# A change to a kernel

A Trainium2 kernel in raw Bass. Each change is traced through the code before it is run; then its result is given, and at the end why.

## The inputs

From the reference program:

~~~python
D_MODEL = 1024
BATCH = 1
SEQ = 512
DEPTH = 2
RET_HEADS = 4
RET_DK = 128
RET_DV = 128
FOX_HEADS = 8
FOX_DH = 64
D_FF = 2816
CHUNK = 128
Q_BLOCK = 128
ROPE_BASE = 10000.0
EPS = 1e-6
RET_QK = RET_HEADS * RET_DK
RET_V = RET_HEADS * RET_DV
FOX_W = FOX_HEADS * FOX_DH
IN_SPLITS = (RET_QK, RET_QK, RET_V, RET_V, FOX_W, FOX_W, FOX_W, FOX_HEADS, D_MODEL, D_MODEL)
IN_COLS = sum(IN_SPLITS)
BLOCK = 128
NORM_EPS = 1e-6
SWA_WINDOW = 128
SWA_HEADS = 4
SWA_KV_HEADS = 2
SWA_HEAD_DIM = 64
CONV_WIDTH = 256
CONV_K = 3
MLA_HEADS = 4
MLA_Q_RANK = 256
MLA_KV_RANK = 128
MLA_NOPE_DIM = 64
MLA_ROPE_DIM = 32
MLA_V_DIM = 64
ROPE_THETA = 10000.0
SB_HEADS = 4
SB_HEAD_DIM = 64
GROUP_WIDTH = 256
N_GROUPS = 4
D_MIX = GROUP_WIDTH * N_GROUPS
A_Q = SWA_HEADS * SWA_HEAD_DIM
A_KV = SWA_KV_HEADS * SWA_HEAD_DIM
SB_W = SB_HEADS * SB_HEAD_DIM
D_IN = int(sum(IN_SIZES))
SPLIT_IDX = [int(v) for v in np.cumsum(IN_SIZES)[:-1]]
_drawn_inputs = setup_inputs
def setup_inputs(seed=0):
    out = dict(first_inputs(seed))
    for name, value in second_inputs(seed + 1).items():
        if name != "x":
            out[name + "_2"] = value
    return out
def setup_inputs(seed=0):
    import zlib
    import numpy as np
    out = dict(_drawn_inputs(seed))
    spreads = {}
    factors = {'ret_norm': 3.362,
     'norm_ffn2': 2.733,
     'attn_sinks_2': 8.0,
     'conv_b_2': 8.0,
     'mla_q_norm_2': 5.922,
     'mla_kv_norm_2': 3.596}
    for name, (base, spread) in spreads.items():
        noise = np.random.default_rng([zlib.crc32(name.encode()), seed]).standard_normal(out[name].shape)
        drawn = base * np.exp(spread * noise) if base else spread * noise
        out[name] = __import__('jax').numpy.asarray(drawn.astype(out[name].dtype))
    for name, factor in factors.items():
        out[name] = (out[name] * factor).astype(out[name].dtype)
    return out
~~~

## The kernel

This version passes the check below. Parts that the changes do not touch are left out, as marked.

~~~python
from contextlib import ExitStack
import numpy as np
import concourse.bass as bass
import concourse.mybir as mybir
F32 = mybir.dt.float32
F32R = mybir.dt.float32r
I32 = mybir.dt.int32
BF16 = mybir.dt.bfloat16
ALU = mybir.AluOpType
ACT = mybir.ActivationFunctionType
AX_X = mybir.AxisListType.X
P = 128
D, S, DEPTH, F = 1024, 512, 2, 2816
KD = D // P
TT = S // P
KF = F // P
RH, RDK = 4, 128
FH, FDH = 8, 64
# ... lines 19 to 41 left out
PLAINS = (6, 4, 4, 4)
SEVENS = tuple(KF - n for n in PLAINS)
PLAIN_AT = tuple(sum(PLAINS[:f]) for f in range(2 * DEPTH))
SEVEN_AT = tuple(sum(SEVENS[:f]) for f in range(2 * DEPTH))
U_FIRST, U_RING = 4, 10
XN_AT = KF - KD
FFN_IN = 2 * KF
# ... lines 49 to 106 left out
class Steps:
    def __init__(self, sem, *names, started=0):
        self.sem, self.names, self.n, self.started = sem, names, len(names), started
    def at(self, round_, name):
        return self.sem, round_ * self.n + (self.names.index(name) + 1 + self.started)
    def before(self, round_):
        return self.sem, round_ * self.n + self.started
def build(nc, stream, x_in, vec, const, mask, decay, rope, ff_w, pos, rows, out):
    ctx = ExitStack()
    with ctx:
# ... lines 117 to 120 left out
        def sem(name):
            return ctx.enter_context(nc.semaphore(name))
        psum = ctx.enter_context(nc.psum_tensor("bank", [P, 8 * S], F32))
        bank = [psum[:, i * S:(i + 1) * S] for i in range(8)]
# ... lines 125 to 192 left out
        MOVING = {name: (four_tiles(urh, 2 * i), four_tiles(url, 2 * i))
                  for i, name in enumerate(("B11", "B21", "B22", "T1", "T2"))}
        MOVING["T3"], MOVING["T4"] = ((four_tiles(xh, i), four_tiles(xl, i)) for i in (0, 2))
# ... lines 196 to 333 left out
        hn = sb("hn", [P, 2, D], F32, out_mem)
        yg = sb("yg", [P, 2, S], F32, out_mem)
        gstd = sb("gstd", [P, 4, TT], F32, out_mem)
        ginv = sb("ginv", [P, 4, TT], F32, out_mem)
        zsum = sb("zsum", [P, 2, TT], F32, out_mem)
        zrest, zstd, zinv, xsum, xstd, xinv = (sb(name, [P, TT], F32, out_mem)
                                               for name in ("zrest", "zstd", "zinv", "xsum", "xstd", "xinv"))
        gap("ygh", 352, out_mem)
        ygh = sb("ygh", [P, KD, S], F32R, out_mem)
        ygl = sb("ygl", [P, KD, S], F32R, out_mem)
        out_mem.close()
        hyb.close()
        raw_in = [sem(f"raw_in{i}") for i in range(RAW_SLOTS)]
        split_hi, split_lo = sem("split_hi_act"), sem("split_lo_dve")
        panel_done = sem("panel_done")
        x_part = [sem(f"x_part{i}") for i in range(X_PARTS)]
        vec_in, const_in, pos_in = sem("vec_in"), sem("const_in"), sem("pos_in")
        mask_in = sem("mask_in")
        tab_in = sem("tab_in")
        memsets = sem("memsets")
        mask_set = sem("mask_set")
        stored = sem("stored")
        half_tile = sem("half_tile_dve")
        resid = Steps(sem("residual_dve"), "X")
        prep = Steps(sem("prep_dve"), "XH", "XL")
        acc = Steps(sem("squares_dve"), "ACC")
        warm_set = sem("warm_set_dve")
        start_h = sem("start_operand_act")
        prep_sq = Steps(sem("prep_act"), "SQ")
        gains_set = sem("both_gains_dve")
        fin_sq = Steps(sem("final_squares_act"), "SQ")
        fin_acc = Steps(sem("final_squares_dve"), "ACC")
        fin_sd = Steps(sem("final_act"), "S2")
        fin_r = Steps(sem("final_dve"), "R1", "A", "B", "R2")
        fin_x = Steps(sem("final_x_dve"), "X")
        chain_col_pe = Steps(sem("chain_col_pe"), "COL")
        chain_bc_pe = Steps(sem("chain_bc_pe"), "BC")
        chain_sd = Steps(sem("chain_act"), "SD")
        chain = Steps(sem("chain_dve"), "RC", "H", "L", "DH", "DG", "RB")
        fin = Steps(sem("ffn_in_dve"), "A", "B", "U")
        fin_act = Steps(sem("ffn_in_act"), "SILU")
# ... lines 375 to 384 stand in the diff
        hidden = Steps(sem("hidden_dve"), "U")
        u_hi, u_lo = Steps(sem("hidden_hi_act"), "H"), Steps(sem("hidden_lo_dve"), "L")
        fout = Steps(sem("ffn_out_pe"), *range(KD))
        tm = Steps(sem("tm_dve"), *[f"RV{i}" for i in range(TT)], *[f"FV{i}" for i in range(TT)])
        ffs = Steps(sem("forget_dve"), "H", "L", "Z", "ZB", "LF", "C", "CH", "CL0", "CL1")
        ffs_pe = Steps(sem("forget_pe"), "FF")
        ffs_act = Steps(sem("forget_act"), "ABS", "EXP", "LN")
        rg = Steps(sem("rg_dve"), "T", started=1)
        rg_act = Steps(sem("rg_act"), "S", started=1)
        ret_sc, ret_pv, ret_tr = (Steps(sem(f"ret_{k}_pe"), "P") for k in ("scores", "values", "turned"))
        ret = Steps(sem("ret_dve"), "Q", "QC", "QS", "QR", "K", "KC", "KS", "KR", "G0", "P0", "P1", "P2", "P3", "G1")
        ret_end = Steps(ret.sem, "Q", "QC", "QS", "QR", "K", "KC", "KS", "KR", "P0", "P1", "P2", "P3", "G0", "G1")
        ret_n = Steps(sem("ret_norm_dve"), "RC", "N0", "N1", "N2", "N3")
        ret_y = Steps(sem("ret_out_dve"), "Y", "YL")
        ret_sw = Steps(sem("ret_swap_act"), "Q0", "Q1", "K0", "K1")
        ret_sq = Steps(sem("ret_norm_act"), "S0", "S1", "S2", "S3", "SD")
        ret_h = Steps(sem("ret_out_act"), "YH")
        fx_set = sem("fox_set_dve")
        fx_s = [Steps(sem(f"fox_scores_{e}_pe"), "P") for e in "ab"]
        fx_v = Steps(sem("fox_values_pe"), "P")
        fx_t = [Steps(sem(f"fox_turned_{e}_pe"), "T0", "T1", "T2") for e in "ab"]
        fx_q = Steps(sem("fox_qk_dve"), "Q", "K")
        fx_p = Steps(sem("fox_rest_dve"), "QA", "QB", "CA", "CB", "KA", "KB")
        fx_r = Steps(sem("fox_qk_act"), "QA", "QB", "RA", "RB", "KA", "GA", "KB", "GB")
        fx_m = [Steps(sem(f"fox_max_{e}_dve"), "M", "N") for e in "ab"]
        fx_n = [Steps(sem(f"fox_normed_{e}_dve"), "R1", "R0", "N") for e in "ab"]
        fx_o = [Steps(sem(f"fox_turned_{e}_dve"), "E") for e in "ab"]
        fx_l = Steps(sem("fox_out_dve"), "YL")
        fx_x = [Steps(sem(f"fox_exp_{e}_act"), "X1", "X0") for e in "ab"]
        fx_c = [Steps(sem(f"fox_turned_{e}_act"), "E0", "E2") for e in "ab"]
        fx_h = Steps(sem("fox_out_act"), "YH")
        mrg_d = Steps(sem("merge_dve"), "G", "R", "F", "M", "L")
        mrg_a = Steps(sem("merge_act"), "SR", "SF", "MH")
        trig = Steps(sem("trig_dve"), "F", "A", *[f"{w}{i}" for w in "sc" for i in range(7)])
        trig_act = Steps(sem("trig_act"), "SIN0", "SIN1", "COS")
        pj = Steps(sem("proj_dve"), "T0", "T1", "T2", "T3", "Q0", "Q1", "KV", "AK", "A0", "A1", "D0", "D1", "E0", "E1")
        lat_pe = Steps(sem("latent_pe"), "COL", "BC")
        lat = Steps(sem("latent_dve"), "SUM", "I", "H", "L", "QH", "GQ", "KH", "GK", "N0", "N1", "L0", "NK", "L1", "LK")
        lat_act = Steps(sem("latent_act"), "S0", "S1", "SK", "DQ", "DK", "H0", "H1", "HK")
        mla = Steps(sem("mla_q_dve"), "Z", "KC", "KM", "KR", *[f"{w}{h}" for h in range(MH) for w in "CSR"])
        mla_act = Steps(sem("mla_q_act"), "KV", "KW", *[f"{w}{h}" for h in range(MH) for w in "PVW"])
# ... lines 426 to 433 left out
        mla_pe = Steps(sem("mla_turned_probs_pe"), "T0", "T1", "T2")
# ... lines 435 to 439 left out
        swa_hi = Steps(sem("swa_operands_act"), "K", "Q0", "Q1")
        swa_lo = Steps(sem("swa_operands_dve"), "K", "Q0", "Q1")
        stick_hi = Steps(sem("stick_operands_act"), "Q0", "K0", "Q1", "K1")
        stick_lo = Steps(sem("stick_operands_dve"), "Q0", "K0", "Q1", "K1")
# ... lines 444 to 446 left out
        swa_pe = Steps(sem("swa_turned_probs_pe"), "T0", "T1")
# ... lines 448 to 454 left out
        sb_keep = Steps(sem("stick_log_dve"), "S0", "S1", "K0", "S2", "K1", "K2")
# ... lines 456 to 460 left out
        gn_pe = Steps(sem("group_pe"), "COL", "T0", "T1", "T2", "BC")
        gn = Steps(sem("group_dve"), "SUM", "I0", "C", "N0", "N1", "I1", "N2", "DG", "B0", "B1")
        gn_act = Steps(sem("group_act"), "S1", "Q0", "Q1", "S0", "D0", "S2", "D1")
# ... lines 464 to 472 left out
        out_pe = Steps(sem("out_pe"), "T0", "T1", "T2")
        out_sq = Steps(sem("out_squares_act"), "H", "Q0", "Q1", "Q2", "Q3")
# ... lines 475 to 506 left out
        def place(name, q):
            b = 4 * (1 - q)
            at = {"Q4": b * S, "Q3": b * S + HALF, "Q7": (b + 1) * S, "Q5": (b + 1) * S + HALF,
                  "Q2": (b + 2) * S, "Q6": (b + 2) * S + HALF, "Q1": 7 * S + q * HALF}[name]
# ... lines 511 to 516 left out
        def block_at(base, name, c):
            s, half = {"A11": (0, 0), "A22": (0, 1), "S3": (1, 0), "S1": (1, 1), "A12": (2, c % 2),
                       "S2": (3, 0), "S4": (3, 1)}[name]
            return (base + s).slot, slice(half * BLOCK, (half + 1) * BLOCK)
        def pair_of(i, c):
            return c if i is None else i * 2 + c
        def panel_at(base, i, c):
            return base + 2 * c if i is None else (base + 2 * c).fours(i)
        def s31_in(f, i, c):
            return sum_add[c % 2], (SEVEN_AT[f] // 2 + c // 2 + 1 + (0 if i is None else i)) * 16
# ... lines 527 to 565 left out
        def _(gp):
            starts = [At(l * (LAYER1 // SLOTS), a) for l in range(DEPTH) for a in (0, AT_FFN2)]
            def load(f, c):
                at = starts[f] + 2 * (PLAINS[f] + c)
                if c >= 2:
                    gp.wait_ge(*w_lo.at(SEVEN_AT[f] + c - 2, "S31"))
# ... lines 572 to 576 left out
            def add(f, c):
                at = starts[f] + 2 * (PLAINS[f] + c) + 1
                gp.wait_ge(sum_load, (SEVEN_AT[f] + c + 1) * 16)
                gp.dma_start(s31[:, c % 2, :, :], twice(stream[at.done(0)][:, 0:BLOCK]), accum_op=ALU.add)\
                  .then_inc(sum_add[c % 2], 16)
            for f in range(2 * DEPTH):
                load(f, 0)
                for c in range(SEVENS[f]):
                    add(f, c)
                    if c < SEVENS[f] - 1:
                        load(f, c + 1)
        @block.tensor
        def _(pe):
# ... lines 590 to 631 left out
                            if first and j == 0:
                                x_ready(n, k)
                            for side, o in enumerate((a, b)):
                                last = mm3(o[:], ((at + half).slot, unit(side * 4 + i)), xh[:, k, :], xl[:, k, :],
                                           k == 0, k == KD - 1)
                        last.then_inc(panel_done, 1)
                        if first and j == late:
                            if half == 1:
                                chain_bc(n, 7)
                            else:
                                if late:
                                    pe.wait_ge(const_in, 16)
                                chain_col(n, 6)
                for j in range(PLAINS[f]):
                    pair(j, idx + 2 * j, PLAIN_AT[f] + j, j < 2 + late)
            def ffn_seven(f, idx):
                base = idx + 2 * PLAINS[f]
                def product(q, name, c, weights, moving):
                    s, cols = block_at(base, weights, c)
                    h, l = MOVING[moving]
                    o = psum[:, place(name, q)]
                    for k in range(4):
                        w = slice(cols.start + k * P, cols.start + (k + 1) * P)
                        pe.matmul(o, wh[:, s, w], h[:, k, :], start=k == 0, stop=False)
                        pe.matmul(o, wh[:, s, w], l[:, k, :], start=False, stop=False)
                        last = pe.matmul(o, wl[:, s, w], h[:, k, :], start=False, stop=k == 3)
                    return last
                def pair(i, c):
                    at, q, start = panel_at(base, i, c), c % 2, i is None and c == 0
                    def r(back=0):
                        return pair_of(i, c - back) + SEVEN_AT[f]
                    panel_ready(at)
                    if start:
                        pe.wait_ge(*nx.at(f, "L22"))
                    elif i is not None or c >= 2:
                        pe.wait_ge(*parts.at(r(2), "Q1"))
                    product(q, "Q1", c, "A11", "B11").then_inc(seven_pe.sem, 1)
                    if start:
                        pe.wait_ge(*nx.at(f, "LT4"))
                    elif i is None and c == 1:
                        pe.wait_ge(*fin.at(PLAIN_AT[f] + PLAINS[f] - 1, "B"))
# ... lines 673 to 686 stand in the diff
                    pair(i, 2)
                    pair(i, 3)
            def ffn_out(f, idx):
                ob = [bank[i] for i in (4, 5, 6, 7, 0, 1, 2, 3)]
                for kt in range(KT_MAJOR):
                    at = idx + kt
                    panel_ready(at)
                    pe.wait_ge(*u_lo.at(f * KF + kt, "L"))
                    h, l = u_place(kt)
                    if kt == 0:
                        pe.wait_ge(*parts.at(SEVEN_AT[f] + SEVENS[f] - 1, "Q1"))
                        pe.wait_ge(*added.at(SEVEN_AT[f] + SEVENS[f] - 2, "D"))
                    for d in range(KD):
                        if kt == 0 and d == 4:
                            pe.wait_ge(*added.at(SEVEN_AT[f] + SEVENS[f] - 1, "D"))
                        last = mm3(ob[d][:], (at.slot, unit(d)), h, l, kt == 0, False)
                    last.then_inc(panel_done, 1)
                rest = KF - KT_MAJOR
                pe.wait_ge(*u_lo.at(f * KF + KF - 1, "L"))
                for u in range(KD * rest):
                    p, d, kt = u // UNITS, u // rest, KT_MAJOR + u % rest
                    if u % UNITS == 0:
                        panel_ready(idx + KT_MAJOR + p)
                    h, l = u_place(kt)
                    last = mm3(ob[d][:], ((idx + KT_MAJOR + p).slot, unit(u % UNITS)), h, l, False, kt == KF - 1)
                    if u % UNITS == UNITS - 1:
                        last.then_inc(panel_done, 1)
                    elif kt == KF - 1:
                        last.then_inc(fout.sem, 1)
            def token_major(idx, banks, cols, ready=None, after_panel=None):
                for p in range(KD // 2):
                    panel_ready(idx + p)
                    for kk in range(2):
                        k = 2 * p + kk
                        if ready:
                            ready(k)
                        for t in range(TT):
                            o = bank[banks[t]][:, 0:cols]
                            w = slice(kk * S, kk * S + cols)
                            tok = slice(t * P, (t + 1) * P)
# ... lines 727 to 846 left out
            def merge(l, idx):
# ... lines 848 to 861 left out
                end = l * (FH // 2) + FH // 2 - 1
                for q in range(2):
# ... lines 864 to 867 left out
                    branch(f, slot, FH // 2, RH, yfh, yfl, None if q else lambda: pe.wait_ge(*fx_l.at(end, "YL")))\
# ... lines 869 to 959 left out
            def stick_after(m, h):
                it = m * BH + h
                for i in range(TT):
# ... lines 963 to 966 left out
                    for j in range(i, TT) if i else (0, 1, 3, 2):
# ... lines 968 to 972 left out
                        for part in (sph, spo):
                            pe.matmul(o[:, c + (j - i) * P:c + S - i * P], tri, part[:, at:at + n],
                                      start=j == i and part is sph, stop=False)
# ... lines 976 to 998 left out
            def hybrid(m):
                q0 = At(0, SECOND + m * LAYER2)
                def turn_x(batch):
                    if m or batch is None:
# ... lines 1003 to 1033 left out
                pe.wait_ge(*pj.at(m, "T3"))
# ... lines 1035 to 1054 left out
                pe.wait_ge(*pj.at(m, "Q1"))
# ... lines 1056 to 1217 left out
                for t, tiles, turned in ((0, first, None), (1, first, None), (0, rest, 2), (1, rest, None),
                                         (2, first, 3), (2, rest, None), (3, first, None), (3, rest, None)):
                    pe.wait_ge(*next_lo.at(t, "AB"[tiles is rest]))
# ... lines 1221 to 1271 left out
        def _(act):
# ... lines 1273 to 1292 left out
            def ffn_in(f, idx):
                late = f == 0
                base = idx + 2 * PLAINS[f]
                def r(i, c):
                    return pair_of(i, c) + SEVEN_AT[f]
                def high_a(i, c):
                    at = panel_at(base, i, c)
                    act.wait_ge(raw_in[at.raw], at.landed())
                    act.wait_ge(panel_done, base.done(-3) if i is None and c == 0 else at.done(-1))
                    act.activation(wh[:, base.slot, :], raw[:, at.raw, :], ACT.Copy).then_inc(split_hi, 1)
                def high_a12(i, c):
                    at = panel_at(base, i, c) + 1
                    act.wait_ge(raw_in[at.raw], at.landed())
                    act.wait_ge(panel_done, base.done(-1) if i is None and c < 2 else at.done(-3))
                    s, cols = block_at(base, "A12", c)
                    act.activation(wh[:, s, cols], raw[:, at.raw, BLOCK:PANEL], ACT.Copy).then_inc(split_hi, 1)
                def high_s24(i, c):
                    act.wait_ge(split_lo, panel_at(base, i, c).done(2))
                    if i is None and c == 0:
                        act.wait_ge(panel_done, base.done(0))
                    else:
                        act.wait_ge(*seven_pe.at(r(i, c - 1), "Q3"))
                    act.activation(wh[:, (base + 3).slot, :], s24[:].rearrange("p a b -> p (a b)"), ACT.Copy).then_inc(w_hi.sem, 1)
                def high_s31(i, c):
                    act.wait_ge(*s31_in(f, i, c))
                    if i is None and c == 0:
                        act.wait_ge(panel_done, base.done(-2))
                    else:
                        act.wait_ge(*seven_pe.at(r(i, c - 1), "Q5"))
                    act.activation(wh[:, (base + 1).slot, :], s31[:, c % 2, :, :].rearrange("p a b -> p (a b)"), ACT.Copy)                       .then_inc(w_hi.sem, 1)
                def first_copy(i, c):
                    act.wait_ge(*seven_pe.at(r(i, c), "Q1"))
                    if i is not None or c >= 2:
                        act.wait_ge(*added.at(r(i, c - 2), "A"))
                    act.activation(first_out[:, c % 2, :], psum[:, place("Q1", c % 2)], ACT.Copy).then_inc(parts.sem, 1)
                def gate(i, c):
                    act.wait_ge(*added.at(r(i, c), "C"))
                    g = gate_w2[:, c % 2, 0:2, :]
                    act.activation(g, g, ACT.Silu).then_inc(gated.sem, 1)
                def silu(j):
                    act.wait_ge(*fin.at(PLAIN_AT[f] + j, "A"))
                    act.activation(ta, ta, ACT.Silu).then_inc(fin_act.sem, 1)
                def moving_high(name, src, ready):
                    act.wait_ge(*nx.at(f, ready))
                    if name in ("T3", "T4"):
# ... lines 1338 to 1351 stand in the diff
                    silu(0)
                    high(idx + 6)
                    moving_high("B11", XN[0, 0], "N7")
                    high(idx + 7)
                    silu(1)
                    moving_high("B21", XN[1, 0], "N7")
                    moving_high("B22", XN[1, 1], "N7")
                    moving_high("T1", XN[0, 0], "T1")
                    silu(2)
                    moving_high("T2", XN[1, 1], "T2")
                    high_a(None, 0)
# ... lines 1363 to 1369 stand in the diff
                        high(idx + 4)
                        high(idx + 5)
                    silu(0)
                    silu(1)
                    high(idx + 6)
                    moving_high("B11", XN[0, 0], "N7")
                    high(idx + 7)
                    moving_high("B21", XN[1, 0], "N7")
                    moving_high("B22", XN[1, 1], "N7")
                    silu(2)
                    high(idx + 8)
                    moving_high("T1", XN[0, 0], "T1")
                    moving_high("T2", XN[1, 1], "T2")
                    high(idx + 9)
                    silu(3)
                    high(idx + 10)
                    high(idx + 11)
                    high_a(None, 0)
                    silu(4)
# ... lines 1389 to 1395 stand in the diff
                with act.Fori(0, SEVENS[f] // 2 - 2) as i:
                    step(i, 2)
                    step(i, 3)
                out0, end = idx + FFN_IN, SEVENS[f] - 1
                step(None, end - 1)
                step(None, end)
                act.wait_ge(panel_done, out0.done(-1))
                high(out0)
                for kt in range(U_FIRST):
                    hidden_high(f, out0, kt)
                act.wait_ge(*seven_pe.at(r(None, end), "Q5"))
                high(out0 + 1)
                gate(None, end)
                high(out0 + 2)
            def hidden_high(f, idx, kt):
                if kt >= PLAINS[f]:
                    act.wait_ge(*hidden.at(SEVEN_AT[f] + kt - PLAINS[f], "U"))
                else:
                    act.wait_ge(*fin.at(PLAIN_AT[f] + kt, "U"))
# ... lines 1415 to 1421 stand in the diff
            def ffn_out(f, n, idx):
                for kt in range(KT_MAJOR):
                    high(idx + kt + LEAD)
                    for later in hidden_ahead(kt):
                        hidden_high(f, idx, later)
                    if f == 0 and kt == 13:
                        rotations()
                squares(n, lambda d: [high(idx + KT_MAJOR + p + LEAD) for p in rest_done(d)])
            def ret_out(it, h):
                act.wait_ge(*ret_y.at(it, "Y"))
                act.activation(yrh[:, h, :], y32[:], ACT.Copy).then_inc(ret_h.sem, 1)
            def retention(l, idx):
                def head(h, first):
                    it = l * RH + h
                    at = idx.fours(h)
                    for src, name in ((tq, "Q"), (tk, "K")):
                        high(at + (LEAD if name == "Q" else 1 + LEAD))
                        act.wait_ge(*ret.at(it, name))
                        if name == "K":
                            act.wait_ge(*ret.at(it, "QS"))
                        act.activation(sw[0:64, :], src[64:128, :], ACT.Copy).then_inc(ret_sw.sem, 1)
                        act.activation(sw[64:128, :], src[0:64, :], ACT.Copy).then_inc(ret_sw.sem, 1)
                        if name == "Q" and not first:
                            ret_out(it - 1, h - 1)
                    high(at + 2 + LEAD)
                    high(at + 3 + LEAD)
                    act.wait_ge(*ret_pv.at(it, "P"))
                    for t in range(TT):
                        act.activation(sw[:, t * P:(t + 1) * P], bank[4][:, t * P:(t + 1) * P], ACT.Square,
                                       accum_out=hsum[:, t:t + 1]).then_inc(ret_sq.sem, 1)
                    act.wait_ge(*ret_sq.at(it, "S3"))
                    act.activation(hstd[:], hsum[:], ACT.Sqrt, bias=eps[:], scale=1.0 / RDK).then_inc(ret_sq.sem, 1)
                head(0, True)
                with act.Fori(1, RH - 1) as h:
                    head(h, False)
                head(RH - 1, False)
                for shift in range(2):
                    fox_queries(l * (FH // 2), shift)
                for e in range(2):
                    fox_keys(l * (FH // 2), e)
                ret_out(l * RH + RH - 1, RH - 1)
# ... lines 1463 to 1574 left out
            def hybrid(m):
# ... lines 1576 to 1662 left out
                def x_turned(batch):
                    if m or batch is None:
# ... lines 1665 to 1696 left out
                for h in range(BH):
# ... lines 1698 to 1707 left out
                    if h == 0:
                        act.wait_ge(*swa_o.at(m * 2 + 1, "O1"))
                        act.wait_ge(*gn_act.at(m, "S1"))
# ... lines 1711 to 1858 left out
        def _(dve):
            def low(at):
                dve.wait_ge(split_hi, at.done())
                dve.tensor_tensor(wl[:, at.slot, :], raw[:, at.raw, :], wh[:, at.slot, :].bitcast(F32),
                                  ALU.subtract).then_inc(split_lo, 1)
# ... lines 1864 to 1912 left out
            def ffn_in(f, n, idx, first_banks):
                late = n == 0
                base = idx + 2 * PLAINS[f]
                def r(i, c):
                    return pair_of(i, c) + SEVEN_AT[f]
# ... lines 1918 to 1924 left out
                def product(j):
                    dve.wait_ge(*fin_act.at(PLAIN_AT[f] + j, "SILU"))
                    dve.wait_ge(*fin.at(PLAIN_AT[f] + j, "B"))
                    dve.tensor_tensor(hid[:, j, :], ta, tb, ALU.mult).then_inc(fin.sem, 1)
# ... lines 1929 to 1937 left out
                                             op1=ALU.subtract).then_inc(nx.sem, 1)
                def low_a(i, c):
                    at = panel_at(base, i, c)
                    dve.wait_ge(split_hi, at.done(1))
                    dve.tensor_tensor(wl[:, base.slot, :], raw[:, at.raw, :], wh[:, base.slot, :].bitcast(F32), ALU.subtract)
                def sum_2(i, c):
                    at = panel_at(base, i, c)
                    dve.wait_ge(*s31_in(f, i, c))
                    if i is not None or c > 0:
                        dve.wait_ge(*w_lo.at(r(i, c - 1), "S24"))
                    dve.tensor_tensor(s24[:, 0, :], s31[:, c % 2, 1, :], raw[:, at.raw, 0:BLOCK], ALU.add)                       .then_inc(split_lo, 1)
                def low_a12(i, c):
                    at = panel_at(base, i, c) + 1
                    dve.wait_ge(split_hi, at.done(1))
                    s, cols = block_at(base, "A12", c)
                    dve.tensor_tensor(wl[:, s, cols], raw[:, at.raw, BLOCK:PANEL], wh[:, s, cols].bitcast(F32),
                                      ALU.subtract)
                def sum_4(i, c):
                    at = panel_at(base, i, c) + 1
                    dve.wait_ge(split_lo, at.done(0))
                    dve.tensor_tensor(s24[:, 1, :], s24[:, 0, :], raw[:, at.raw, BLOCK:PANEL], ALU.add)                       .then_inc(split_lo, 1)
                def low_s24(i, c):
                    dve.wait_ge(*w_hi.at(r(i, c), "S24"))
                    dve.tensor_tensor(wl[:, (base + 3).slot, :], s24[:].rearrange("p a b -> p (a b)"), wh[:, (base + 3).slot, :].bitcast(F32),
                                      ALU.subtract).then_inc(w_lo.sem, 1)
                def low_s31(i, c):
                    dve.wait_ge(*w_hi.at(r(i, c), "S31"))
                    dve.tensor_tensor(wl[:, (base + 1).slot, :], s31[:, c % 2, :, :].rearrange("p a b -> p (a b)"),
                                      wh[:, (base + 1).slot, :].bitcast(F32), ALU.subtract).then_inc(w_lo.sem, 1)
                def add_a(i, c):
                    q = c % 2
                    dve.wait_ge(*parts.at(r(i, c), "Q1"))
                    dve.wait_ge(*seven_pe.at(r(i, c), "Q6"))
                    dve.tensor_tensor(gate_w2[:, q, 0:3:2, :], two_places("Q2", "Q6", q), twice(first_out[:, q, :]),
                                      ALU.add).then_inc(added.sem, 1)
                def add_b(i, c):
                    q = c % 2
                    dve.wait_ge(*added.at(r(i, c), "A"))
                    dve.wait_ge(*seven_pe.at(r(i, c), "Q5"))
                    dve.tensor_tensor(w34[:], two_places("Q7", "Q5", q), twice(gate_w2[:, q, 2, :]), ALU.add)                       .then_inc(added.sem, 1)
# ... lines 1978 to 1983 stand in the diff
                def hidden_tile(i, c):
                    dve.wait_ge(*gated.at(r(i, c), "S"))
                    dve.wait_ge(*added.at(r(i, c), "D"))
                    dve.scalar_tensor_tensor(out=hid[:, pair_of(i, c) + PLAINS[f], :].rearrange("p (a b) -> p a b", b=HALF),
# ... lines 1988 to 2012 stand in the diff
                    low(idx + 4)
                    low(idx + 5)
                    product(0)
                    for d in range(KD):
                        normed(d)
                    evicted(1)
                    low(idx + 6)
                    product(1)
                    low(idx + 7)
                    moving_low("B11", XN[0, 0], "H11")
                    moving_low("B21", XN[1, 0], "H21")
                    moving_low("B22", XN[1, 1], "H22")
                    moving_difference((0, 0), (0, 0), (0, 1), "L11")
                    moving_difference((0, 1), (1, 1), (0, 1), "T1")
                    evicted(2)
                    moving_difference((1, 1), (0, 0), (1, 1), "T3", -1.0)
                    moving_difference((1, 0), (1, 1), (1, 0), "T2", -1.0)
                    product(2)
                    moving_low("T1", XN[0, 0], "HT1")
                    moving_low("T2", XN[1, 1], "HT2")
                    low_a(None, 0)
                    sum_2(None, 0)
                    moving_low("T3", XN[0, 1], "HT3")
                    moving_low("T4", XN[1, 0], "HT4")
# ... lines 2037 to 2043 stand in the diff
                    if not late:
                        low(idx + 4)
                        low(idx + 5)
                    for d in range(4):
                        normed(d)
                    product(0)
                    evicted(1)
                    for d in range(4, KD):
                        normed(d)
                    product(1)
                    low(idx + 6)
                    moving_low("B11", XN[0, 0], "H11")
                    low(idx + 7)
                    moving_low("B21", XN[1, 0], "H21")
                    moving_low("B22", XN[1, 1], "H22")
                    evicted(2)
                    moving_difference((0, 0), (0, 0), (0, 1), "L11")
                    moving_difference((0, 1), (1, 1), (0, 1), "T1")
                    product(2)
                    low(idx + 8)
                    moving_difference((1, 1), (0, 0), (1, 1), "T3", -1.0)
                    moving_difference((1, 0), (1, 1), (1, 0), "T2", -1.0)
                    moving_low("T1", XN[0, 0], "HT1")
                    low(idx + 9)
                    moving_low("T2", XN[1, 1], "HT2")
                    evicted(3)
                    product(3)
                    low(idx + 10)
                    low(idx + 11)
                    low_a(None, 0)
                    sum_2(None, 0)
                    evicted(4)
                    product(4)
                    moving_low("T3", XN[0, 1], "HT3")
                    moving_low("T4", XN[1, 0], "HT4")
# ... lines 2079 to 2085 stand in the diff
                with dve.Fori(0, SEVENS[f] // 2 - 2) as i:
                    step(i, 2)
# ... lines 2088 to 2097 stand in the diff
                low(out0 + 1)
                hidden_tile(None, end)
                low(out0 + 2)
            def hidden_low(f, kt):
                dve.wait_ge(*u_hi.at(f * KF + kt, "H"))
                h, l = u_place(kt)
                dve.tensor_tensor(l, hid[:, kt, :], h.bitcast(F32), ALU.subtract).then_inc(u_lo.sem, 1)
            def ffn_out(f, n, idx):
                for kt in range(KT_MAJOR):
                    low(idx + kt + LEAD)
                    for later in hidden_ahead(kt):
                        hidden_low(f, later)
                    if f == 0 and kt == 2:
                        dve.wait_ge(mask_in, 16)
                        dve.tensor_copy(masks[:], mask32[:]).then_inc(mask_set, 1)
                        dve.wait_ge(pos_in, 16)
                        angles()
                    if f == 0 and kt == 5:
                        reduced("s", ang, 0.0, "A")
                    if f == 0 and kt == 9:
                        reduced("c", turn, 0.25, "s6")
                rest = KF - KT_MAJOR
                steps = 0
                for d in range(KD):
                    done = (d + 1) * rest
                    if done % UNITS == 0:
                        dve.wait_ge(panel_done, (idx + KT_MAJOR).done(done // UNITS))
                    else:
                        dve.wait_ge(fout.sem, f * (KD - 2) + steps + 1)
                        steps += 1
                    dve.scalar_tensor_tensor(out=x[:, d, :], in0=bank[(4 + d) % 8][:], scalar=0.5,
                                             in1=x[:, d, :], op0=ALU.mult, op1=ALU.add).then_inc(resid.sem, 1)
                    if d == 0 and n == FINAL:
                        dve.wait_ge(gains_set, 1)
                    prepare(n, d, n)
                    add_squares(n, d)
                    for p in rest_done(d):
                        low(idx + KT_MAJOR + p + LEAD)
            def ret_norm(it):
                dve.wait_ge(*ret_sq.at(it, "SD"))
                dve.reciprocal(hinv[:], hstd[:]).then_inc(ret_n.sem, 1)
# ... lines 2139 to 2230 left out
            def fox_turned(it, e, first):
                dve.wait_ge(*fx_t[e].at(it, "T1"))
# ... lines 2233 to 2399 left out
            def hybrid(m):
# ... lines 2401 to 2442 left out
                dve.wait_ge(*lat_act.at(m, "S1"))
# ... lines 2444 to 2552 left out
                for h in range(MH):
# ... lines 2554 to 2557 left out
                    dve.wait_ge(*mla_pe.at(it, "T1"))
# ... lines 2559 to 2572 left out
                    elif h == 2:
                        rest(swa_lo, swa_hi, "Q1", aql[:, 1, :], aq[:, 1, :], aqh[:, 1, :])
                    elif h == MH - 1:
                        stick_rests(0)
                for h in range(SWH):
# ... lines 2578 to 2584 left out
                    dve.wait_ge(*swa_pe.at(it, "T1"))
# ... lines 2586 to 2600 left out
                    if h == SWH - 1:
                        dve.wait_ge(*gn_act.at(m, "Q1"))
# ... lines 2603 to 2894 left out
def ffn_panels(f, w_in, w_out):
    both = w_in.reshape(2, KD // 2, P, 2, KF, P).transpose(4, 0, 2, 3, 1, 5)
    both = both.reshape(2 * KF, P, 2, BLOCK)
    seven = both[2 * PLAINS[f]:].reshape(SEVENS[f], 2, P, 2, BLOCK)
    seven = np.stack([seven[:, (0, 1), :, (0, 1)], seven[:, (0, 1), :, (1, 0)]])
    both[2 * PLAINS[f]:] = seven.transpose(2, 0, 3, 1, 4).reshape(2 * SEVENS[f], P, 2, BLOCK)
    both = both.reshape(2 * KF, P, PANEL)
# ... lines 2902 to 2984 left out
~~~

## The check

Each version is built for the chip and then run in the instruction-level simulator with its race detector on. The run must end, and the outputs must be finite and agree with the reference within bounds. A version can fail by a data race, a semaphore race, a deadlock, NaN or inf, wrong values, a read of memory that it has not written, or a refusal by the build. The simulator fills memory that was never written with NaN and refuses most reads of bytes that still belong to an earlier tile.

## Change 1, to the kernel above

~~~diff
--- before.py
+++ after.py
@@ -375,10 +375,10 @@
         nx = Steps(sem("normed_dve"), *[f"N{d}" for d in range(KD)], "L11", "L21", "L22", "T1", "T3", "T2", "T4",
                    "LT1", "LT2", "LT3", "LT4")
         nx_act = Steps(sem("normed_act"), "H11", "H21", "H22", "HT1", "HT2", "HT3", "HT4")
-        seven_pe = Steps(sem("seven_products_pe"), "Q1", "Q6", "Q3", "Q5")
+        seven_pe = Steps(sem("seven_products_pe"), "Q1", "Q5", "Q6", "Q3")
         sum_load, sum_add = sem("weights_loaded"), [sem(f"weights_added_{q}") for q in range(2)]
-        w_hi = Steps(sem("weight_sums_act"), "S24", "S31")
-        w_lo = Steps(sem("weight_rests_dve"), "S24", "S31")
+        w_hi = Steps(sem("weight_sums_act"), "S31", "S24")
+        w_lo = Steps(sem("weight_rests_dve"), "S31", "S24")
         parts = Steps(sem("first_product_act"), "Q1")
         added = Steps(sem("products_added_dve"), "A", "B", "C", "D")
         gated = Steps(sem("gate_act"), "S")
@@ -673,14 +673,14 @@
                     else:
                         pe.wait_ge(*added.at(r(2), "D"))
                     product(q, "Q4", c, "A22", "T4").then_inc(panel_done, 1)
+                    pe.wait_ge(*w_lo.at(r(), "S31"))
+                    product(q, "Q7", c, "S3", "T3")
+                    product(q, "Q5", c, "S1", "T1").then_inc(seven_pe.sem, 1)
                     panel_ready(at + 1)
                     product(q, "Q2", c, "A12", "B21").then_inc(panel_done, 1)
                     pe.wait_ge(*w_lo.at(r(), "S24"))
                     product(q, "Q6", c, "S2", "T2").then_inc(seven_pe.sem, 1)
                     product(q, "Q3", c, "S4", "B22").then_inc(seven_pe.sem, 1)
-                    pe.wait_ge(*w_lo.at(r(), "S31"))
-                    product(q, "Q7", c, "S3", "T3")
-                    product(q, "Q5", c, "S1", "T1").then_inc(seven_pe.sem, 1)
                 pair(None, 0)
                 pair(None, 1)
                 with pe.Fori(0, SEVENS[f] // 2 - 1) as i:
@@ -1338,14 +1338,14 @@
                         act.wait_ge(panel_done, base.done(-1))
                     act.activation(MOVING[name][0], src, ACT.Copy).then_inc(nx_act.sem, 1)
                 def step(i, c):
-                    high_s31(i, c)
-                    first_copy(i, c)
+                    high_s24(i, c)
                     if i is not None or c > 0:
                         gate(i, c - 1)
+                    first_copy(i, c)
                     if i is not None or c < SEVENS[f] - 1:
                         high_a(i, c + 1)
                         high_a12(i, c + 1)
-                        high_s24(i, c + 1)
+                        high_s31(i, c + 1)
                 if PLAINS[f] == 4:
                     high(idx + 4)
                     high(idx + 5)
@@ -1363,7 +1363,7 @@
                     moving_high("T3", XN[0, 1], "T3")
                     moving_high("T4", XN[1, 0], "T4")
                     high_a12(None, 0)
-                    high_s24(None, 0)
+                    high_s31(None, 0)
                     silu(3)
                 else:
                     if not late:
@@ -1389,7 +1389,7 @@
                     moving_high("T3", XN[0, 1], "T3")
                     moving_high("T4", XN[1, 0], "T4")
                     high_a12(None, 0)
-                    high_s24(None, 0)
+                    high_s31(None, 0)
                     silu(5)
                 for c in range(2):
                     step(None, c)
@@ -1415,7 +1415,7 @@
                 if kt < U_FIRST:
                     act.wait_ge(panel_done, idx.done(-2 * SEVENS[f]))
                 elif kt < U_FIRST + U_RING:
-                    act.wait_ge(*seven_pe.at(SEVEN_AT[f] + SEVENS[f] - 1, "Q5"))
+                    act.wait_ge(*seven_pe.at(SEVEN_AT[f] + SEVENS[f] - 1, "Q3"))
                 else:
                     act.wait_ge(panel_done, u_free(idx, kt))
                 act.activation(u_place(kt)[0], hid[:, kt, :], ACT.Copy).then_inc(u_hi.sem, 1)
@@ -1978,6 +1978,7 @@
                 def add_c(i, c):
                     q = c % 2
                     dve.wait_ge(*added.at(r(i, c), "B"))
+                    dve.wait_ge(*seven_pe.at(r(i, c), "Q3"))
                     dve.tensor_tensor(gate_w2[:, q, 1, :], psum[:, place("Q3", q)], w34[:, 1, :], ALU.add)                       .then_inc(added.sem, 1)
                 def add_d(i, c):
                     dve.tensor_tensor(up[:], two_places("Q4", "Q5", c % 2), twice(w34[:, 0, :]), ALU.add)                       .then_inc(added.sem, 1)
@@ -1988,25 +1989,25 @@
                                              in0=gate_w2[:, c % 2, 0:2, :], scalar=-1.0, in1=up[:], op0=ALU.mult,
                                              op1=ALU.mult).then_inc(hidden.sem, 1)
                 def outputs(i, c):
-                    add_b(i, c)
                     add_c(i, c)
                     add_d(i, c)
-                def step(i, c):
+                def step(i, c, last=None):
                     if i is not None or c > 0:
-                        add_b(i, c - 1)
                         add_c(i, c - 1)
-                    low_s31(i, c)
+                        add_d(i, c - 1)
+                    low_s24(i, c)
                     if i is not None or c > 0:
-                        add_d(i, c - 1)
                         hidden_tile(i, c - 1)
                     if i is not None or c < SEVENS[f] - 1:
                         low_a(i, c + 1)
                         sum_2(i, c + 1)
                         low_a12(i, c + 1)
                         sum_4(i, c + 1)
+                        low_s31(i, c + 1)
+                    if last:
+                        last()
                     add_a(i, c)
-                    if i is not None or c < SEVENS[f] - 1:
-                        low_s24(i, c + 1)
+                    add_b(i, c)
                 dve.wait_ge(*chain.at(n, "RB"))
                 if PLAINS[f] == 4:
                     evicted(0)
@@ -2037,7 +2038,7 @@
                     low_a12(None, 0)
                     sum_4(None, 0)
                     evicted(3)
-                    low_s24(None, 0)
+                    low_s31(None, 0)
                     product(3)
                 else:
                     evicted(0)
@@ -2079,7 +2080,7 @@
                     low_a12(None, 0)
                     sum_4(None, 0)
                     evicted(5)
-                    low_s24(None, 0)
+                    low_s31(None, 0)
                     product(5)
                 step(None, 0)
                 step(None, 1)
@@ -2088,10 +2089,7 @@
                     step(i, 3)
                 out0, end = idx + FFN_IN, SEVENS[f] - 1
                 step(None, end - 1)
-                step(None, end)
-                low(out0)
-                hidden_low(f, 0)
-                hidden_low(f, 1)
+                step(None, end, lambda: (low(out0), hidden_low(f, 0), hidden_low(f, 1)))
                 outputs(None, end)
                 hidden_low(f, 2)
                 hidden_low(f, 3)
~~~

### Trace

1. The diff, hunk by hunk.
 - Steps lists: `seven_pe` becomes Q1, Q5, Q6, Q3; `w_hi` and `w_lo` become S31, S24.
 - PE `pair`: Q7 and Q5 (slot base+1, bank b+1) move ahead of Q2, Q6, Q3.
 - ACT `step`: `high_s24(c)` first, then `gate(c-1)`, `first_copy(c)`, `high_a`, `high_a12`, `high_s31(c+1)`.
 - ACT prologues, both branches: `high_s31(None, 0)` replaces `high_s24(None, 0)`.
 - `hidden_high`: the ring wait names Q3 instead of Q5.
 - DVE `add_c`: a new wait on Q3.
 - DVE `outputs` and `step`: B moves to the end of step c, C and D of c-1 lead, `low_s24(c)` and `low_s31(c+1)` trade places, and a `last` callback is added.
 - DVE prologues: `low_s31(None, 0)`. Tail: `low(out0)` and two `hidden_low` calls move before `add_a(end)`.

2. Do the increments match the new name orders?
 - PE per pair: Q1, Q5, Q6, Q3 each increment `seven_pe.sem`; Q4 and Q2 increment `panel_done`, in the old order.
 - `w_lo`: prologue S31(0)=1, step 0 gives S24(0)=2 and S31(1)=3, step 1 gives S24(1)=4. The last step issues only S24(17) when SEVENS is 18, for 36 in all.
 - `w_hi` runs the same sequence.
 - `added`: step 0 gives A(0), B(0); step 1 gives C(0), D(0), A(1), B(1); the tail's `outputs` gives C(end), D(end). This is A, B, C, D per round. The counts agree.

3. Banks. For c even, b=4: Q4 and Q3 share bank 4, Q7 and Q5 bank 5, Q2 and Q6 bank 6, Q1 the first half of bank 7. For c odd the banks are 0, 1, 2 and the other half of 7. Each product finishes its accumulation before the next opens, so a start flag clears no open group.
 - `add_a(c)` waits Q6 and reads bank b+2; PE then has only Q3 (bank b) left in the pair.
 - `add_b(c)` waits A and Q5 and reads bank b+1. Q3 in flight writes bank b, so no collision.
 - `add_c` reads bank b, which PE is writing during Q3. The added `dve.wait_ge(*seven_pe.at(r(i, c), "Q3"))` closes that. `add_d` follows it on the same queue and reads Q4 and Q5 after Q3 too.
 - PE reuses these banks at c+2 with Q4 behind `added.at(r(2), "D")`; D is still the last of the four readers.

4. Can Q1(c+1) in bank 7 meet `first_copy(c)`, now later behind `gate(c-1)`? PE needs `panel_ready` for panel c+1; its helper body is left out, but the panel's `split_lo` increment is in `sum_2(c+1)`, after `low_a(c+1)` and hence `high_a(c+1)`. ACT still issues `first_copy(c)` before `high_a(c+1)`, and the Trainium skill's ScalarE and PSUM pages give ScalarE's queue as strict FIFO. Ordered.

5. First pair: could Q7(0), now earlier, write bank 5 before the plain part's last eviction? It waits S31(0), produced by `low_s31(None, 0)` placed after `evicted(3)` or `evicted(5)`. Its moving operands are ready because Q4(0) already waited `nx` LT4, the last nx step. For c=1, Q4 waits `fin` B first. Closed.

6. Weight slots. `base.done(-3)`, `-2`, `-1`, `0` for the four places imply a ring of four.
 - Slot base+1: `high_s31(c+1)` waits Q5(c), the last reader of S3 and S1, so early overwrite is safe. `low_s31` follows `w_hi`. At c=0, `base.done(-2)` covers panel base-3.
 - Slot base+3: `high_s24(c)` waits Q3(c-1), the last reader of S2 and S4. At c=0 it waits `base.done(0)`.
 - A12 and A11 waits on `panel_done` keep their meaning, since Q4 precedes Q2 as before.

7. Source buffers. `sum_2(c+1)` overwrites s24 after `w_lo` S24(c); `low_s24(c)` waited on ACT's read of s24, so these two readers are done, and the third, `sum_4(c)`, precedes `low_s24(c)` on DVE. For s31, `gp.wait_ge(*w_lo.at(SEVEN_AT[f] + c - 2, "S31"))` now fires earlier. The other reader, `sum_2(c-2)`, precedes `low_s31(c-2)` in the same DVE step, and `sum_4` even waits for its `split_lo`; the ACT reader is covered by `w_hi`. Closed.

8. DVE temporaries. w34 is single: `add_b(c-1)` ends step c-1, `add_c` and `add_d` of c-1 open step c, and `add_b(c)` ends it. `add_c` waits for B. `up` is written by D(c-1) and read by `hidden_tile(c-1)`, which waits D, before D(c). gate_w2 half q is rewritten by `add_a(c)` one step after `hidden_tile(c-2)`, which waited on the gate.

9. Deadlock, middle trip c=5.
 - ACT: `high_s24(5)` needs `sum_4(5)` from DVE step 4 and Q3(4). `gate(4)` needs C(4), at the head of DVE step 5, needing Q3(4). `first_copy(5)` needs Q1(5) and A(3). `high_s31(6)` needs Q5(5).
 - PE: Q7(5) needs S31(5) from step 4; Q6(5) needs S24(5), needing nothing later from PE than Q3(4).
 - DVE: `hidden_tile(4)` needs `gate(4)`, which precedes `first_copy(5)`; `low_a(6)` needs Q4(5) by way of `high_a(6)`. No cycle. The first trip has the same shape without c-1.

10. Last step, end=17. The callback waits for `high(out0)` and u_hi(0), u_hi(1). ACT reaches these after `high_s24(17)`, `gate(16)`, `first_copy(17)` and Q4(17); the plain hidden tiles need nothing later. `add_a(17)` is behind the callback, but ACT needs C(17) only at `gate(None, end)`, after all four `hidden_high` calls. PE's end pair needs D(15) and S24(17), both earlier. No cycle.

11. Is Q5 still enough for the tail overwrites? `high(out0 + 1)` rewrites slot base+1: Q5(17) is its last reader. `high(out0 + 2)` rewrites the A12 slot, which Q2(17), now after Q5, may still read. Between them stands `gate(None, end)`, which waits C(17), hence Q3(17), issued after Q2 on TensorE; the Trainium skill's PSUM page says matmuls complete in program order. Closed.

12. Are the early `hidden_low(0)` and `(1)` safe while Q2, Q6 or Q3 run? `u_place` is left out. Its first four places were guarded only by plain-panel completion in `hidden_high`, while the ring used for kt 4 to 13 waits for the last product. The printed waits put the first four outside the moving operands, and the ring wait now names Q3, the true last product. No printed conflict.

13. No operand shape, allocation or engine changes. The riskiest new access is `add_c` reading the bank Q3 fills, closed by the added Q3 wait; next is the A12 slot overwrite, closed by the gate's wait on C. No fault survives, so a pass is forecast; the left-out `u_place` and `panel_ready` carry the remaining doubt.

Verdict before the run: it passes the check (chance of passing: 87 in 100).

### Result

The version passed the check. It also gave the right result on a Trainium2 chip.

## Why change 1 passed

A near version failed with a data race:

~~~text
PsumBankConflict: PSUM bank conflict (core 0): DVE READ(bank) and the earlier PE WRITE(bank) both use PSUM bank 4, partitions 0-31, and nothing orders them: the earlier instruction is PE instruction #383 and engine DVE is only synchronized with PE instructions through #371.
Prior Instruction I-797 :  PE Matmult out=[dt.float32@bank_set+2304:[[4096, 128], [1, 256]]] in=[dt.float32r@urh_set+2816:[[5120, 128], [1, 256]], dt.float32r@wl_set+3968:[[4096, 128], [1, 128]]] start_tensor_calc=False stop_tensor_calc=True tile_size=(128, 128) tile_position=(0, 0)  update:S[seven_products_pe]++1
[cut]
~~~

From that version to this one:

~~~diff
--- before.py
+++ after.py
@@ -1979,4 +1979,5 @@
                     q = c % 2
                     dve.wait_ge(*added.at(r(i, c), "B"))
+                    dve.wait_ge(*seven_pe.at(r(i, c), "Q3"))
                     dve.tensor_tensor(gate_w2[:, q, 1, :], psum[:, place("Q3", q)], w34[:, 1, :], ALU.add)                       .then_inc(added.sem, 1)
                 def add_d(i, c):
~~~

The change makes Q3 the last product of a pair and moves Q5 ahead of it. `add_c` reads `psum[:, place("Q3", q)]`. Of the waits in the `add_` functions, the latest in PE order, the added line aside, is then `add_a`'s wait on Q6, and PE issues Q3 directly after Q6. `add_c`'s wait on `added` B adds nothing newer, because B waits only A and Q5. Before the change, `add_b`'s wait on Q5 covered Q3, since Q5 was the last product. The line that now keeps the order is `dve.wait_ge(*seven_pe.at(r(i, c), "Q3"))`.

The near version lacks exactly that line. Its message names a DVE read of bank 4 against PE instruction #383, with DVE synchronized only through #371. The gap of 12 is the size of one `product`: four k with three matmuls each. The write `bank_set+2304` with 256 columns is the second half of bank 4, where `place` puts Q3 for q=0. The weights `wl_set+3968` lie in slot base+3's upper half, and the `update:S[seven_products_pe]++1` marks the product's last matmul. The message is cut before it names the DVE instruction; `add_c` is the first DVE read of bank 4 after the wait on Q6, and the wait added in it alone ended the fault. The message supplies the rule: two engines using one PSUM bank and partitions need an order. The PSUM page agrees.

The trace in hindsight. The forecast was right. Step 3 decided it: it named the Q3 write in bank b, the `add_c` read and the added wait. False in part: step 4 cites the ScalarE page for a strict FIFO queue, which that page does not state; the PSUM page does, and so does the TensorE page, so its conclusion stands. Step 5 is true as written: the `nx` list ends in LT4, and LT1 and LT3, which Q5 and Q7 need, come before it. Steps 4 and 12 rested on the left-out `panel_ready` and `u_place`; the `SEVENS` of 18 in step 2 holds for the later entries of `PLAINS`, and 16 holds for the first. The pass settles those doubts for the simulator, and the chip run gave the right result.

To carry over. When products on one engine are reordered, find each reader that was covered only by a wait on the former last product, and check that it is now ordered behind the last product that writes its own PSUM bank.
